# Conformer convolution and chunkwise retention block with SwiGLU and gated embedding

A Trainium2 kernel in Tile, and a series of changes to it. Each change is traced through the code, then its result is given.

The kernel walks one list of weight units, `order`; `prepare` loads each into a `raw` tile and splits it into a high and a low F32R half (`wh`/`wl`, four slots each, or rows of `early` for the first two units), and `mm3` forms every split product from three matmuls accumulated in PSUM. The mixer phase interleaves GLU blocks, depthwise convolution taps on the vector engine, rotary projections, and retention and layer-norm generators that `step()` advances. After it come the output projection with its norm, the SwiGLU feed-forward, the down projection into eight open PSUM banks, and the sigmoid-gated embedding phase that writes `out`. Large activations share nine `act` slots, half-row temporaries share three `tmp` slots, and PSUM is divided into four `ps_b` and four `ps_m` banks. The scheduler orders all of this from tile accesses: a slot is taken at the first write and returned when every access to the tile is done.

## The reference

~~~python
import jax, jax.numpy as jnp
from jax import lax
import numpy as np
D_MODEL = 1024
BATCH = 1
SEQ = 1024
DEPTH = 1
D_MIX = D_MODEL
D_CONV = D_MIX // 2
D_RET = D_MIX - D_CONV
N_RET_HEADS = 4
RET_HEAD_DIM = D_RET // N_RET_HEADS
CONV_WIDTH = 31
CHUNK = 128
D_FF = ((8 * D_MODEL // 3 + 255) // 256) * 256
D_PLE = 256
ROPE_BASE = 10000.0
EPS = 1e-6
D_IN = 2 * D_CONV + 4 * D_RET
kernel_name = "hymba_conformer_retention_block"
def rmsnorm(x, w):
    xf = x.astype(jnp.float32)
    y = xf * lax.rsqrt(jnp.mean(xf * xf, axis=-1, keepdims=True) + EPS)
    return (y * w.astype(jnp.float32)).astype(x.dtype)
def layernorm(x, w, b):
    xf = x.astype(jnp.float32)
    mu = jnp.mean(xf, axis=-1, keepdims=True)
    var = jnp.mean(jnp.square(xf - mu), axis=-1, keepdims=True)
    y = (xf - mu) * lax.rsqrt(var + EPS)
    return (y * w.astype(jnp.float32) + b.astype(jnp.float32)).astype(x.dtype)
def rotary(t, pos):
    half = t.shape[-1] // 2
    freqs = ROPE_BASE ** (-jnp.arange(half, dtype=jnp.float32) / half)
    ang = pos[:, None] * freqs[None, :]
    cos = jnp.cos(ang)[None, :, None, :]
    sin = jnp.sin(ang)[None, :, None, :]
    t1, t2 = t[..., :half], t[..., half:]
    return jnp.concatenate([t1 * cos - t2 * sin, t1 * sin + t2 * cos], axis=-1)
def conformer_conv(u_a, u_b, dw_w, dw_b, ln_w, ln_b):
    u = u_a * jax.nn.sigmoid(u_b)
    y = lax.conv_general_dilated(
        u, dw_w[:, None, :].astype(u.dtype), window_strides=(1,),
        padding=[(CONV_WIDTH - 1, 0)],
        dimension_numbers=("NWC", "WIO", "NWC"),
        feature_group_count=D_CONV)
    y = y + dw_b
    y = layernorm(y, ln_w, ln_b)
    return jax.nn.silu(y)
def chunkwise_retention(q, k, v):
    b, s, h, dh = q.shape
    nc = s // CHUNK
    log_g = jnp.log(1.0 - 2.0 ** (-5.0 - jnp.arange(h, dtype=jnp.float32)))
    idx = jnp.arange(CHUNK, dtype=jnp.float32)
    rel = idx[:, None] - idx[None, :]
    decay_in = jnp.where(rel >= 0, jnp.exp(log_g[:, None, None] * jnp.maximum(rel, 0.0)), 0.0)
    q_decay = jnp.exp(log_g[:, None] * (idx + 1.0))[None, :, :, None]
    k_decay = jnp.exp(log_g[:, None] * (CHUNK - 1.0 - idx))[None, :, :, None]
    chunk_decay = jnp.exp(log_g * CHUNK)[None, :, None, None]
    def to_chunks(t):
        return t.reshape(b, nc, CHUNK, h, dh).transpose(1, 0, 3, 2, 4)
    def step(state, qkv):
        qc, kc, vc = qkv
        scores = jnp.einsum("bhid,bhjd->bhij", qc, kc) * decay_in[None]
        inner = jnp.einsum("bhij,bhjd->bhid", scores, vc)
        cross = jnp.einsum("bhid,bhde->bhie", qc, state) * q_decay
        new_state = state * chunk_decay + jnp.einsum("bhjd,bhje->bhde", kc * k_decay, vc)
        return new_state, inner + cross
    state0 = jnp.zeros((b, h, dh, dh), jnp.float32)
    _, out = lax.scan(step, state0, (to_chunks(q), to_chunks(k), to_chunks(v)))
    return out.transpose(1, 0, 3, 2, 4).reshape(b, s, h, dh)
def retention_group(hq, hk, hv, hg):
    b, s, _ = hq.shape
    shp = (b, s, N_RET_HEADS, RET_HEAD_DIM)
    pos = jnp.arange(s, dtype=jnp.float32)
    q = rotary(hq.reshape(shp).astype(jnp.float32), pos)
    k = rotary(hk.reshape(shp).astype(jnp.float32), pos) * (RET_HEAD_DIM ** -0.5)
    v = hv.reshape(shp).astype(jnp.float32)
    o = chunkwise_retention(q, k, v)
    o = o * lax.rsqrt(jnp.mean(o * o, axis=-1, keepdims=True) + EPS)
    o = o.reshape(b, s, D_RET).astype(hg.dtype)
    return jax.nn.silu(hg) * o
def setup_inputs(seed: int = 0) -> dict:
    key = jax.random.key(seed)
    ks = jax.random.split(key, 20)
    f32 = jnp.float32
    def nrm(k, shape, scale):
        return jax.random.normal(k, shape, f32) * scale
    def gain(k, shape):
        return 1.0 + 0.01 * jax.random.normal(k, shape, f32)
    L = DEPTH
    return {
        "x": nrm(ks[0], (BATCH, SEQ, D_MODEL), 1.0),
        "p": nrm(ks[1], (DEPTH, BATCH, SEQ, D_PLE), 1.0),
        "mix_pre_norm": gain(ks[2], (L, D_MODEL)),
        "w_in": nrm(ks[3], (L, D_MODEL, D_IN), D_MODEL ** -0.5),
        "conv_dw_w": nrm(ks[4], (L, CONV_WIDTH, D_CONV), CONV_WIDTH ** -0.5),
        "conv_dw_b": nrm(ks[5], (L, D_CONV), 0.01),
        "conv_ln_w": gain(ks[6], (L, D_CONV)),
        "conv_ln_b": nrm(ks[7], (L, D_CONV), 0.01),
        "w_out": nrm(ks[8], (L, D_MIX, D_MODEL), D_MIX ** -0.5),
        "mix_post_norm": gain(ks[9], (L, D_MODEL)),
        "ffn_pre_norm": gain(ks[10], (L, D_MODEL)),
        "w_ffn_gate": nrm(ks[11], (L, D_MODEL, D_FF), D_MODEL ** -0.5),
        "w_ffn_up": nrm(ks[12], (L, D_MODEL, D_FF), D_MODEL ** -0.5),
        "w_ffn_down": nrm(ks[13], (L, D_FF, D_MODEL), D_FF ** -0.5),
        "ffn_post_norm": gain(ks[14], (L, D_MODEL)),
        "w_ple_gate": nrm(ks[15], (L, D_MODEL, D_MODEL), D_MODEL ** -0.5),
        "w_ple_proj": nrm(ks[16], (L, D_PLE, D_MODEL), D_PLE ** -0.5),
        "ple_post_norm": gain(ks[17], (L, D_MODEL)),
    }
def reference(x, p, mix_pre_norm, w_in, conv_dw_w, conv_dw_b, conv_ln_w, conv_ln_b,
              w_out, mix_post_norm, ffn_pre_norm, w_ffn_gate, w_ffn_up, w_ffn_down,
              ffn_post_norm, w_ple_gate, w_ple_proj, ple_post_norm):
    for i in range(DEPTH):
        h = rmsnorm(x, mix_pre_norm[i])
        u = h @ w_in[i]
        c0, c1 = D_CONV, 2 * D_CONV
        u_a, u_b = u[..., :c0], u[..., c0:c1]
        hq = u[..., c1:c1 + D_RET]
        hk = u[..., c1 + D_RET:c1 + 2 * D_RET]
        hv = u[..., c1 + 2 * D_RET:c1 + 3 * D_RET]
        hg = u[..., c1 + 3 * D_RET:]
        y_conv = conformer_conv(u_a, u_b, conv_dw_w[i], conv_dw_b[i], conv_ln_w[i], conv_ln_b[i])
        y_ret = retention_group(hq, hk, hv, hg)
        y = jnp.concatenate([y_conv, y_ret], axis=-1) @ w_out[i]
        x = x + rmsnorm(y, mix_post_norm[i])
        h = rmsnorm(x, ffn_pre_norm[i])
        f = (jax.nn.silu(h @ w_ffn_gate[i]) * (h @ w_ffn_up[i])) @ w_ffn_down[i]
        x = x + rmsnorm(f, ffn_post_norm[i])
        e = jax.nn.sigmoid(x @ w_ple_gate[i]) * (p[i].astype(x.dtype) @ w_ple_proj[i])
        x = x + rmsnorm(e, ple_post_norm[i])
    return x
_drawn_inputs = setup_inputs
def setup_inputs(seed=0):
    import zlib
    import numpy as np
    out = dict(_drawn_inputs(seed))
    spreads = {}
    factors = {'mix_pre_norm': 12.188,
     'conv_dw_b': 15.701,
     'conv_ln_w': 36.962,
     'conv_ln_b': 38.432,
     'mix_post_norm': 32.619,
     'ffn_pre_norm': 39.768,
     'ffn_post_norm': 175.449,
     'ple_post_norm': 200.0}
    for name, (base, spread) in spreads.items():
        noise = np.random.default_rng([zlib.crc32(name.encode()), seed]).standard_normal(out[name].shape)
        drawn = base * np.exp(spread * noise) if base else spread * noise
        out[name] = __import__('jax').numpy.asarray(drawn.astype(out[name].dtype))
    for name, factor in factors.items():
        out[name] = (out[name] * factor).astype(out[name].dtype)
    return out
~~~

## The kernel

This version passes the check below.

~~~python
import math
from contextlib import ExitStack
import concourse.bass as bass
import concourse.tile as tile
from concourse import mybir
from concourse._compat import with_exitstack
F32 = mybir.dt.float32
F32R = mybir.dt.float32r
AF = mybir.ActivationFunctionType
ALU = mybir.AluOpType
P = 128
S = 1024
D = 1024
NT = S // P
KC = D // P
HALF = 512
NC = 4
NH = 4
TAPS = 31
DFF = 2816
NM = DFF // P
EPS = 1e-6
WARM = 15
GAMMA = [1.0 - 2.0 ** (-5.0 - h) for h in range(NH)]
V_CW = 0
V_CB = NC * TAPS
V_LW = V_CB + NC
V_LB = V_LW + NC
V_MW = V_LB + NC
V_N = V_MW + KC
C_ID = 0
C_TRI = P
C_GP = 2 * P
C_GK = C_GP + NH
C_GQ = C_GK + NH
C_GQ2 = C_GQ + NH
C_MH = C_GQ2 + NH
C_N = C_MH + NT
@with_exitstack
def block_kernel(ctx: ExitStack, tc: tile.TileContext, a, out):
    nc = tc.nc
    const = ctx.enter_context(tc.tile_pool(name="const", bufs=1))
    wp = ctx.enter_context(tc.tile_pool(name="wp", bufs=4))
    io = ctx.enter_context(tc.tile_pool(name="io", bufs=3))
    act = ctx.enter_context(tc.tile_pool(name="act", bufs=9))
    sm = ctx.enter_context(tc.tile_pool(name="sm", bufs=4))
    ps_b = ctx.enter_context(tc.tile_pool(name="ps_b", bufs=4, space=bass.MemoryType.PSUM))
    ps_m = ctx.enter_context(tc.tile_pool(name="ps_m", bufs=4, space=bass.MemoryType.PSUM))
    dram = ctx.enter_context(tc.tile_pool(name="dram", bufs=1, space=bass.MemoryType.DRAM))
    def bank(pool=None):
        pool = pool or ps_m
        nm = "bb" if pool is ps_b else "mb"
        return pool.tile([P, HALF], F32, name=nm, tag=nm)
    def tmp():
        return io.tile([P, HALF], F32, name="tmp", tag="tmp", bufs=3)
    def wb_half(name, c):
        w = io.tile([P, HALF], F32, name="wbh", tag="wbh", bufs=1)
        bcast_row(w, a[name][c * HALF:(c + 1) * HALF])
        return w
    def small(n=1, name="st", bufs=6):
        return sm.tile([P, n], F32, name=name, tag=f"{name}{n}", bufs=bufs)
    def slot(dt, name):
        return act.tile([P, 4 * S], dt, name=name, tag="act")
    def rows(t):
        return [t[:, i * S:(i + 1) * S] for i in range(4)]
    def halves(t):
        return t.rearrange("p (k x) -> p k x", k=KC)
    def f32(t):
        return t.bitcast(F32)
    cst = const.tile([P, C_N], F32, name="cst")
    vec = const.tile([P, V_N], F32, name="vec")
    junk = const.tile([P, HALF], F32, name="junk")
    ssa = const.tile([P, NT], F32, name="ssa")
    ident = cst[:, C_ID:C_ID + P]
    tri = cst[:, C_TRI:C_TRI + P]
    def split(dst_hi, dst_lo, src, pool_lo=False):
        nc.scalar.copy(out=dst_hi, in_=src)
        eng = nc.gpsimd if pool_lo else nc.vector
        eng.tensor_tensor(out=dst_lo, in0=src, in1=f32(dst_hi), op=ALU.subtract)
    def mm3(ps, sh, sl, mh, ml, first, last):
        nc.tensor.matmul(ps, lhsT=sh, rhs=mh, start=first, stop=False)
        nc.tensor.matmul(ps, lhsT=sh, rhs=ml, start=False, stop=False)
        nc.tensor.matmul(ps, lhsT=sl, rhs=mh, start=False, stop=last)
    def load_split(src, dst_hi, dst_lo, pool_lo=False):
        raw = wp.tile(list(src.shape), F32, name="raw", tag="raw", bufs=2)
        nc.sync.dma_start(out=raw, in_=src)
        split(dst_hi, dst_lo, raw, pool_lo)
    order = []
    A_BLOCK = {}
    def add_block(b):
        A_BLOCK[b] = len(order)
        order.append(a["w_in"][b])
    B_, K_, Q_, G_ = 4, 12, 8, 20
    for c in range(2):
        add_block(B_ + c)
        add_block(c)
        if c == 0:
            first_v = len(order)
            order += [a["w_v"][j] for j in range(4)]
    for h in range(NH):
        add_block(K_ + h)
        add_block(Q_ + h)
        if h < 2:
            add_block(B_ + h + 2)
            add_block(h + 2)
        elif h == 2:
            add_block(G_)
    for h in range(1, NH):
        add_block(G_ + h)
    n_pool = len(order)
    first_out = len(order)
    order += [a["w_out"][c, j] for c in range(2) for j in range(4)]
    first_gate = len(order)
    for m in range(NM):
        order += [a["w_gate"][m], a["w_up"][m]]
    NPAIR = NM // 2
    first_down = len(order)
    order += [a["w_down"][c, j] for c in range(2) for j in range(NPAIR)]
    first_ple = len(order)
    order += [a["w_ple_gate"][c, j] for c in range(2) for j in range(4)]
    early = slot(F32R, "early")
    units = {}
    made = [0]
    def buffers(i):
        if i < 2:
            r = rows(early)
            return r[2 * i], r[2 * i + 1]
        return [wp.tile([P, S], F32R, name="w" + n, tag="w" + n, bufs=4) for n in "hl"]
    def prepare(upto):
        while made[0] < min(upto, len(order)):
            i = made[0]
            src = order[i]
            with tc.high_priority(offset=400 if i > 5 else 0):
                hi, lo = [b.rearrange("p (k x) -> p k x", k=src.shape[1]) for b in buffers(i)]
                if i > 1:
                    load_split(src, hi, lo, pool_lo=5 < i < n_pool)
                else:
                    for k in (slice(0, 4), slice(4, KC)):
                        load_split(src[:, k, :], hi[:, k, :], lo[:, k, :])
            units[i] = hi, lo
            made[0] += 1
    def unit(i):
        prepare(i + 4)
        return units[i]
    def rsqrt_mean(ss, n, scale, bias=EPS):
        ms = small(n, "ms")
        nc.gpsimd.tensor_scalar(out=ms, in0=ss, scalar1=scale, scalar2=bias, op0=ALU.mult, op1=ALU.add)
        r = small(n, "rs")
        nc.gpsimd.tensor_tensor(out=r, in0=ms, in1=cst[:, C_MH:C_MH + n], op=ALU.pow)
        return r
    def sumsq(src, dst):
        ss = small(1, "ss")
        nc.scalar.activation(out=dst, in_=src, func=AF.Square, accum_out=ss)
        return ss
    def to_features(src, t, dst):
        c0 = (t % 4) * P
        for g in range(2):
            ps = bank()
            for j in range(4):
                k = 4 * g + j
                nc.tensor.transpose(ps[:, j * P:(j + 1) * P], src[:, k * P:(k + 1) * P], ident)
            split(dst[0][:, 4 * g:4 * g + 4, c0:c0 + P], dst[1][:, 4 * g:4 * g + 4, c0:c0 + P],
                  ps.rearrange("p (k x) -> p k x", k=4))
    def tile_mm(ps, parts, ws, t):
        cs = slice((t % 4) * P, (t % 4 + 1) * P)
        src_hi, src_lo = parts[t // 4]
        for j in range(4):
            hi, lo = ws[j]
            for i in range(2):
                k = 2 * j + i
                mm3(ps, src_hi[:, k, cs], src_lo[:, k, cs], hi[:, i, :], lo[:, i, :], k == 0, k == KC - 1)
    def block_mm(w, src):
        hi, lo = w
        ps = bank(ps_b)
        for k in range(KC):
            mm3(ps, hi[:, k, :], lo[:, k, :], src[0][:, k, :], src[1][:, k, :], k == 0, k == KC - 1)
        return ps
    HS = [slice(0, HALF), slice(HALF, S)]
    def bcast_row(dst, src):
        nc.sync.dma_start(out=dst, in_=src.partition_broadcast(P))
    R = [slot(F32R, f"R{i}") for i in range(4)]
    A = [slot(F32, f"A{i}") for i in range(3)]
    hs = [(halves(R[0]), halves(R[1])), (halves(R[2]), halves(R[3]))]
    yc = slot(F32, "yc")
    v = halves(A[0])
    cosT, sinT, *u_rows = rows(A[1])
    kT_, qT_, kd_, sg_ = rows(A[2])
    rb = wp.tile([P, S], F32, name="rb", tag="auxh", bufs=1)
    r8 = const.tile([P, NT], F32, name="r8")
    ones = u_rows[1][:, 0:P]
    nc.gpsimd.memset(ones, 1.0)
    nc.scalar.copy(out=junk[:, 0:1], in_=ones[:, 0:1])
    warm = bank()
    for _ in range(WARM):
        nc.tensor.matmul(warm[:, 0:P], lhsT=ones, rhs=ones, start=True, stop=True)
    nc.sync.dma_start(out=vec, in_=a["vec"])
    sq = rows(A[0])
    def square(k):
        nc.scalar.activation(out=sq[k % 4], in_=rows(yc)[k % 4], func=AF.Square)
        if k % 2:
            dst = kT_ if k == 1 else qT_
            nc.gpsimd.tensor_tensor(out=dst, in0=sq[k % 4 - 1], in1=sq[k % 4], op=ALU.add)
            if k > 1:
                nc.vector.tensor_tensor(out=kT_, in0=kT_, in1=qT_, op=ALU.add)
    for k in range(KC):
        xk = rows(yc)[k % 4]
        for h_ in HS if k == 0 else [slice(0, S)]:
            nc.sync.dma_start(out=xk[:, h_], in_=a["xT"][k][:, h_])
            if k == 0 and h_ is HS[0]:
                prepare(0)
        mw = vec[:, V_MW + k:V_MW + k + 1]
        for hf in range(2):
            hi, lo = hs[hf][0][:, k, :], hs[hf][1][:, k, :]
            nc.scalar.activation(out=hi, in_=xk[:, HS[hf]], func=AF.Copy, scale=mw)
            nc.vector.scalar_tensor_tensor(out=lo, in0=xk[:, HS[hf]], scalar=mw, in1=f32(hi),
                                           op0=ALU.mult, op1=ALU.subtract)
        if k < 2:
            prepare(k + 1)
        if k > 0:
            square(k - 1)
        if k == 2:
            nc.sync.dma_start(out=cst, in_=a["cst"])
        if k > 4:
            prepare(k - 2)
    square(KC - 1)
    prepare(6)
    nc.sync.dma_start(out=cosT, in_=a["cosT"])
    nc.sync.dma_start(out=sinT, in_=a["sinT"])
    def row_scales():
        ss = bank()
        for t in range(NT):
            nc.tensor.matmul(ss[:, t:t + 1], lhsT=kT_[:, t * P:(t + 1) * P], rhs=ones[:, 0:1], start=True, stop=True)
        ms = small(NT, "ms")
        nc.vector.tensor_scalar(out=ms, in0=ss[:, 0:NT], scalar1=1.0 / D, scalar2=EPS, op0=ALU.mult, op1=ALU.add)
        nc.gpsimd.tensor_tensor(out=r8, in0=ms, in1=cst[:, C_MH:C_MH + NT], op=ALU.pow)
        for t in range(NT):
            nc.vector.tensor_scalar(out=kd_[:, t * P:(t + 1) * P], in0=ident, scalar1=r8[:, t:t + 1], scalar2=None,
                                    op0=ALU.mult)
        yield
        for hf in range(2):
            ps = bank()
            nc.tensor.matmul(ps, lhsT=ones, rhs=kd_[:, HS[hf]], start=True, stop=True)
            nc.scalar.copy(out=rb[:, HS[hf]], in_=ps)
    yrow = rows(yc) + [None] * NH
    wv = [unit(first_v + j) for j in range(4)]
    def v_tile(t):
        ps = bank(ps_m if t < 1 else ps_b)
        tile_mm(ps, hs, wv, t)
        nc.scalar.activation(out=v[:, t, :], in_=ps, func=AF.Copy, scale=r8[:, t:t + 1])
    taps = []
    chains = []
    def step(n=4):
        for _ in range(min(n, len(taps))):
            taps.pop(0)()
        for c in list(chains):
            if next(c, c) is c:
                chains.remove(c)
    def glu(c):
        u = u_rows[c % 2]
        wb_, wa = unit(A_BLOCK[B_ + c]), unit(A_BLOCK[c])
        if c == 0:
            acc = [bank(ps_b) for _ in range(4)]
            for k in range(KC):
                for n in range(4):
                    w, h_ = (wb_, wa)[n // 2], hs[n % 2]
                    mm3(acc[n], w[0][:, k, :], w[1][:, k, :], h_[0][:, k, :], h_[1][:, k, :], k == 0, k == KC - 1)
            scales = row_scales()
            next(scales)
            v_tile(0)
            next(scales, None)
        for hf in range(2):
            m = tmp()
            nc.vector.tensor_tensor(out=m, in0=acc[hf] if c == 0 else block_mm(wb_, hs[hf]), in1=rb[:, HS[hf]], op=ALU.mult)
            nc.scalar.activation(out=sg_[:, HS[hf]], in_=m, func=AF.Sigmoid)
            nc.gpsimd.tensor_tensor(out=sg_[:, HS[hf]], in0=sg_[:, HS[hf]], in1=rb[:, HS[hf]], op=ALU.mult)
            step()
        for hf in range(2):
            nc.vector.tensor_tensor(out=u[:, HS[hf]], in0=acc[2 + hf] if c == 0 else block_mm(wa, hs[hf]),
                                    in1=sg_[:, HS[hf]], op=ALU.mult)
            if hf == 0:
                step()
        def tap(s):
            j = V_CW + c * TAPS + 30 - s
            if s == 0:
                nc.vector.tensor_scalar(out=yrow[c], in0=u, scalar1=vec[:, j:j + 1],
                                        scalar2=vec[:, V_CB + c:V_CB + c + 1], op0=ALU.mult, op1=ALU.add)
            else:
                nc.vector.scalar_tensor_tensor(out=yrow[c][:, s:], in0=u[:, :S - s], scalar=vec[:, j:j + 1],
                                               in1=yrow[c][:, s:], op0=ALU.mult, op1=ALU.add)
        taps.extend((lambda s=s: tap(s)) for s in range(TAPS))
        step()
    def rotary(b, dst, then=None):
        w = unit(A_BLOCK[b])
        for hf in range(2):
            ps = block_mm(w, hs[hf])
            m1, m2 = tmp(), tmp()
            nc.vector.tensor_tensor(out=m1, in0=ps, in1=cosT[:, HS[hf]], op=ALU.mult)
            nc.vector.tensor_tensor(out=m2[0:64, :], in0=ps[64:128, :], in1=sinT[64:128, HS[hf]], op=ALU.mult)
            nc.vector.tensor_tensor(out=m2[64:128, :], in0=ps[0:64, :], in1=sinT[0:64, HS[hf]], op=ALU.mult)
            nc.gpsimd.tensor_tensor(out=dst[:, HS[hf]], in0=m1, in1=m2, op=ALU.add)
            if hf == 1 and then is not None:
                chains.append(then)
            step()
    def retention(h, kT, qT):
        hd = slice(h * P, (h + 1) * P)
        kd = kd_.rearrange("p (c x) -> p c x", c=NT)
        for hf in range(2):
            pt = bank()
            for j in range(4):
                c = 4 * hf + j
                nc.tensor.transpose(pt[:, j * P:(j + 1) * P], kT[:, c * P:(c + 1) * P], ident)
            nc.scalar.activation(out=kd[:, 4 * hf:4 * hf + 4, :], in_=pt.rearrange("p (c x) -> p c x", c=4),
                                 func=AF.Copy, scale=cst[:, C_GK + h:C_GK + h + 1])
        yield
        state = None
        ons = []
        for hf in range(2):
            st_ps = bank()
            kv_ps = bank()
            for j in range(4):
                c = 4 * hf + j
                cs = slice(c * P, (c + 1) * P)
                js = slice(j * P, (j + 1) * P)
                nc.tensor.matmul(st_ps[:, js], lhsT=kT[:, cs], rhs=qT[:, cs], start=True, stop=True)
                if c < NT - 1:
                    nc.tensor.matmul(kv_ps[:, js], lhsT=kd[:, c, :], rhs=v[:, c, hd], start=True, stop=True)
            yield
            o_ps = bank()
            ss = small(4, "so")
            for j in range(4):
                c = 4 * hf + j
                cs = slice(c * P, (c + 1) * P)
                js = slice(j * P, (j + 1) * P)
                pT = sm.tile([P, P], F32, name="pT", tag="pT", bufs=2)
                nc.vector.scalar_tensor_tensor(out=pT, in0=st_ps[:, js], scalar=cst[:, C_GP + h:C_GP + h + 1],
                                               in1=tri, op0=ALU.mult, op1=ALU.mult)
                nc.tensor.matmul(o_ps[:, js], lhsT=pT, rhs=v[:, c, hd], start=True, stop=c == 0)
                if c > 0:
                    nc.tensor.matmul(o_ps[:, js], lhsT=qT[:, cs], rhs=state, start=False, stop=True)
                if c < NT - 1:
                    new = sm.tile([P, P], F32, name="state", tag="state", bufs=2)
                    if c == 0:
                        nc.vector.tensor_copy(out=new, in_=kv_ps[:, js])
                    else:
                        nc.vector.scalar_tensor_tensor(out=new, in0=state, scalar=float(GAMMA[h] ** P),
                                                       in1=kv_ps[:, js], op0=ALU.mult, op1=ALU.add)
                    state = new
                nc.scalar.activation(out=junk[:, js], in_=o_ps[:, js], func=AF.Square, accum_out=ss[:, j:j + 1])
            ms = small(4, "ms")
            nc.gpsimd.tensor_scalar(out=ms, in0=ss, scalar1=cst[:, C_GQ2 + h:C_GQ2 + h + 1], scalar2=EPS,
                                    op0=ALU.mult, op1=ALU.add)
            r = small(4, "rs")
            nc.gpsimd.tensor_tensor(out=r, in0=ms, in1=cst[:, C_MH:C_MH + 4], op=ALU.pow)
            r2 = small(4, "r2")
            nc.gpsimd.tensor_scalar(out=r2, in0=r, scalar1=cst[:, C_GQ + h:C_GQ + h + 1], scalar2=None, op0=ALU.mult)
            on = tmp()
            for j in range(4):
                js = slice(j * P, (j + 1) * P)
                nc.scalar.activation(out=on[:, js], in_=o_ps[:, js], func=AF.Copy, scale=r2[:, j:j + 1])
            ons.append(on)
            yield
        for hf in range(2):
            pt = bank()
            for j in range(4):
                js = slice(j * P, (j + 1) * P)
                nc.tensor.transpose(pt[:, js], ons[hf][:, js], ident)
            nc.scalar.copy(out=yrow[NC + h][:, HS[hf]], in_=pt)
            yield
    def conv_norm():
        nt = u_rows + [cosT, sinT]
        for t in range(NT):
            ps = bank()
            for c in range(NC):
                nc.tensor.transpose(ps[:, c * P:(c + 1) * P], yrow[c][:, t * P:(t + 1) * P], ident)
            bs = small(6, "bs")
            nc.vector.bn_stats(out=bs, in_=ps)
            mv = small(2, "mv")
            nc.vector.bn_aggr(out=mv, in_=bs)
            r = rsqrt_mean(mv[:, 1:2], 1, 1.0)
            nc.vector.tensor_scalar(out=nt[t // 2][:, HS[t % 2]], in0=ps, scalar1=mv[:, 0:1], scalar2=r,
                                    op0=ALU.subtract, op1=ALU.mult)
            if t in (1, 3, 5):
                yield
        for hf in range(2):
            for c in range(NC):
                ps = bank()
                for t in range(4 * hf, 4 * hf + 4):
                    o = (t % 2) * HALF + c * P
                    nc.tensor.transpose(ps[:, (t % 4) * P:(t % 4 + 1) * P], nt[t // 2][:, o:o + P], ident)
                nc.scalar.activation(out=yrow[c][:, HS[hf]], in_=ps, func=AF.Silu, scale=vec[:, V_LW + c:V_LW + c + 1],
                                     bias=vec[:, V_LB + c:V_LB + c + 1])
            yield
    def gate(h, hf, late=False):
        s_ = tmp()
        nc.vector.tensor_tensor(out=s_, in0=block_mm(unit(A_BLOCK[G_ + h]), hs[hf]), in1=rb[:, HS[hf]], op=ALU.mult)
        nc.scalar.activation(out=s_, in_=s_, func=AF.Silu)
        step()
        yh = yrow[NC + h][:, HS[hf]]
        def mult():
            nc.vector.tensor_tensor(out=yh, in0=yh, in1=s_, op=ALU.mult)
        if late:
            return mult
        mult()
    def y_split(hf):
        hi, lo = hs[hf]
        for k in list(range(NC, KC)) + list(range(NC)):
            split(hi[:, k, :], lo[:, k, :], yrow[k][:, HS[hf]])
    glu(0)
    yh = slot(F32, "yh")
    yrow[NC:] = rows(yh)
    for tab in (cosT, sinT):
        nc.gpsimd.tensor_tensor(out=tab, in0=tab, in1=rb, op=ALU.mult)
    for t in range(1, NT):
        v_tile(t)
        step()
    glu(1)
    for h in range(NH):
        kT = kT_ if h < 3 else sg_
        rotary(K_ + h, kT)
        rotary(Q_ + h, qT_, retention(h, kT, qT_))
        if h < 2:
            glu(h + 2)
        elif h == 2:
            for hf in range(2):
                gate(0, hf)
    step(len(taps))
    chains.append(conv_norm())
    gate(1, 0)
    gate(2, 0)
    mult = gate(3, 0, late=True)
    gate(1, 1)
    gate(2, 1)
    mult()
    y_split(0)
    gate(3, 1)
    assert not chains and not taps
    y_split(1)
    x1_d = dram.tile([S, D], F32, name="x1_d")
    y0 = halves(A[0])
    x_rows = rows(A[1])
    *hn_rows, wb2 = rows(A[2])
    bcast_row(wb2, a["ffn_pre"])
    def half0(t, ps, dst, wb):
        nc.gpsimd.tensor_scalar(out=ssa[:, t:t + 1], in0=sumsq(ps, junk), scalar1=1.0 / D, scalar2=EPS,
                                op0=ALU.mult, op1=ALU.add)
        nc.vector.tensor_tensor(out=dst, in0=ps, in1=wb, op=ALU.mult)
    def half1(t, ps, y_, wb, x, out=None):
        ss = sumsq(ps, junk)
        d = tmp()
        nc.vector.tensor_tensor(out=d, in0=ps, in1=wb, op=ALU.mult)
        r = rsqrt_mean(ss, 1, 1.0 / D, ssa[:, t:t + 1])
        for c, s_ in enumerate((y_, d)):
            nc.vector.scalar_tensor_tensor(out=x[:, HS[c]], in0=s_, scalar=r, in1=x[:, HS[c]],
                                           op0=ALU.mult, op1=ALU.add)
            if out is not None:
                nc.sync.dma_start(out=out[:, HS[c]], in_=x[:, HS[c]])
    wb = wb_half("mix_post", 0)
    w = [unit(first_out + j) for j in range(4)]
    for t in range(NT):
        ps = bank(ps_b)
        tile_mm(ps, hs, w, t)
        half0(t, ps, y0[:, t, :], wb)
    R += [slot(F32R, "R4"), slot(F32R, "R5")]
    h2 = [(halves(R[4]), halves(R[5])), (halves(R[0]), halves(R[1]))]
    late = []
    wb = wb_half("mix_post", 1)
    w = [unit(first_out + 4 + j) for j in range(4)]
    for t in range(NT):
        ps = bank(ps_b)
        tile_mm(ps, hs, w, t)
        x1, hn = x_rows[t % 2], hn_rows[t % 3]
        nc.sync.dma_start(out=x1, in_=a["x"][t * P:(t + 1) * P, :])
        half1(t, ps, y0[:, t, :], wb, x1)
        nc.sync.dma_start(out=x1_d[t * P:(t + 1) * P, :], in_=x1)
        r = rsqrt_mean(sumsq(x1, hn), 1, 1.0 / D)
        nc.vector.scalar_tensor_tensor(out=hn, in0=x1, scalar=r, in1=wb2, op0=ALU.mult, op1=ALU.mult)
        late.append((hn, t, h2[t // 4]))
        if t > 1:
            to_features(*late.pop(0))
    A += [slot(F32, "A3"), slot(F32, "A4")]
    fr = [r for t in A for r in rows(t)]
    fr += [wp.tile([P, S], F32, name="aux" + n, tag="aux" + n, bufs=1) for n in "hl"]
    def swiglu(m, hf):
        s_ = tmp()
        nc.scalar.activation(out=s_, in_=block_mm(unit(first_gate + 2 * m), h2[hf]), func=AF.Silu)
        nc.vector.tensor_tensor(out=fr[m][:, HS[hf]], in0=block_mm(unit(first_gate + 2 * m + 1), h2[hf]),
                                in1=s_, op=ALU.mult)
    for m, hf in [(0, 0), (1, 0), (0, 1), (1, 1)] + [(m, hf) for m in range(2, NM) for hf in range(2)]:
        swiglu(m, hf)
        if late:
            to_features(*late.pop(0))
    fs = [R[4], R[5], R[0]]
    y4 = halves(slot(F32, "y4"))
    TAIL = 2
    LAG = 3
    x2 = rows(A[3]) + rows(A[4])
    for c in range(2):
        wb = wb_half("ffn_post", c)
        acc = [bank(ps_b if t % 2 else ps_m) for t in range(NT)]
        ready = []
        for j in range(NPAIR):
            s_ = rows(fs[(c * NPAIR + j) % 3])
            for i in range(2):
                split(s_[i], s_[2 + i], fr[2 * j + i])
            w = unit(first_down + c * NPAIR + j)
            ready.append((s_, w))
            def part(t, j, i):
                s_, (hi, lo) = ready[j]
                cs = slice(t * P, (t + 1) * P)
                mm3(acc[t], s_[i][:, cs], s_[2 + i][:, cs], hi[:, i, :], lo[:, i, :],
                    j == 0 and i == 0, j == NPAIR - 1 and i == 1)
            if j < NPAIR - TAIL:
                for i in range(2):
                    for t in [0, 2, 4, 6, 1, 3, 5, 7]:
                        part(t, j, i)
            if c == 1 and j == 5:
                x2T = [(halves(slot(F32R, "R6")), halves(slot(F32R, "R7")))]
                pT = rows(slot(F32R, "pT"))
                for k in range(2):
                    load_split(a["p"][k], pT[k], pT[2 + k])
        if c == 1:
            free = fs[(2 * NPAIR - 3) % 3]
            pw = [r.rearrange("p (k x) -> p k x", k=2) for r in rows(free)]
            for n in range(2):
                load_split(a["w_ple_proj"][n], pw[n], pw[2 + n])
            x2T.append(tuple(halves(r) for r in fs if r is not free))
            for t in range(NT):
                nc.sync.dma_start(out=x2[t], in_=x1_d[t * P:(t + 1) * P, :])
        for t in range(NT):
            for j in range(NPAIR - TAIL, NPAIR):
                for i in range(2):
                    part(t, j, i)
            if c == 0:
                half0(t, acc[t], y4[:, t, :], wb)
            else:
                half1(t, acc[t], y4[:, t, :], wb, x2[t])
                late.append((x2[t], t, x2T[t // 4]))
                if t > LAG - 1:
                    to_features(*late.pop(0))
    while late and late[0][1] < 4:
        to_features(*late.pop(0))
    e0 = y4
    for c in range(2):
        wb = wb_half("ple_post", c)
        w = [unit(first_ple + 4 * c + j) for j in range(4)]
        for t in range(NT):
            ts_ = slice(t * P, (t + 1) * P)
            ps = bank(ps_b)
            tile_mm(ps, x2T, w, t)
            pe = bank()
            for k in range(2):
                mm3(pe, pT[k][:, ts_], pT[2 + k][:, ts_], pw[c][:, k, :], pw[2 + c][:, k, :], k == 0, k == 1)
            if late:
                to_features(*late.pop(0))
            sg = tmp()
            nc.scalar.activation(out=sg, in_=ps, func=AF.Sigmoid)
            nc.vector.tensor_tensor(out=sg, in0=pe, in1=sg, op=ALU.mult)
            if c == 0:
                half0(t, sg, e0[:, t, :], wb)
            else:
                half1(t, sg, e0[:, t, :], wb, x2[t], out[t * P:(t + 1) * P, :])
def _constants():
    import numpy as np
    half = 64
    ex = (-np.arange(half, dtype=np.float32) / np.float32(half)).astype(np.float64)
    fr = np.power(10000.0, ex).astype(np.float32)
    ang = (np.arange(S, dtype=np.float32)[:, None] * fr[None, :]).astype(np.float64).T
    cos, sin = np.cos(ang), np.sin(ang)
    cosT = np.concatenate([cos, cos], 0).astype(np.float32)
    sinT = np.concatenate([sin, -sin], 0).astype(np.float32)
    c = np.zeros((P, C_N), np.float64)
    c[:, C_ID:C_ID + P] = np.eye(P)
    j = np.arange(P)
    c[:, C_TRI:C_TRI + P] = (j[:, None] <= j[None, :])
    scale = P ** -0.5
    for h in range(NH):
        lg = math.log(GAMMA[h])
        c[:, C_GP + h] = scale * np.exp(-lg * (j + 1))
        c[:, C_GK + h] = scale * np.exp(lg * (P - 1 - j))
        c[:, C_GQ + h] = np.exp(lg * (j + 1))
        c[:, C_GQ2 + h] = np.exp(2 * lg * (j + 1)) / P
    c[:, C_MH:C_MH + NT] = -0.5
    return c.astype(np.float32), cosT, sinT
def _layout(i):
    import numpy as np
    g = {k: np.asarray(v) for k, v in i.items()}
    def cols(w, n):
        k, m = w.shape
        return np.ascontiguousarray(w.reshape(k // P, P, m // n, n).transpose(2, 1, 0, 3))
    def pairs(w, n=2):
        k = w.shape[0]
        return np.ascontiguousarray(w.reshape(k // 256, 2, P, n, HALF).transpose(3, 0, 2, 1, 4))
    def chan(v):
        return v.reshape(NC, P).T
    cw = g["conv_dw_w"][0].T.reshape(NC, P, TAPS).transpose(1, 0, 2).reshape(P, NC * TAPS)
    vec = np.concatenate([cw, chan(g["conv_dw_b"][0]), chan(g["conv_ln_w"][0]), chan(g["conv_ln_b"][0]),
                          g["mix_pre_norm"][0].reshape(KC, P).T], 1)
    cst, cosT, sinT = _constants()
    return {
        "x": g["x"][0], "xT": g["x"][0].T.reshape(KC, P, S), "p": np.ascontiguousarray(g["p"][0, 0].T.reshape(2, P, S)), "w_in": cols(g["w_in"][0], P), "w_v": pairs(np.ascontiguousarray(g["w_in"][0][:, 2048:2560]), 1)[0],
        "vec": np.ascontiguousarray(vec),
        "w_out": pairs(g["w_out"][0]), "w_gate": cols(g["w_ffn_gate"][0], P), "w_up": cols(g["w_ffn_up"][0], P),
        "w_down": pairs(g["w_ffn_down"][0]), "w_ple_gate": pairs(g["w_ple_gate"][0]),
        "w_ple_proj": pairs(g["w_ple_proj"][0])[:, 0], "mix_post": g["mix_post_norm"][0],
        "ffn_pre": g["ffn_pre_norm"][0], "ffn_post": g["ffn_post_norm"][0], "ple_post": g["ple_post_norm"][0],
        "cst": cst, "cosT": cosT, "sinT": sinT,
    }
def kernel(**inputs):
    import numpy as np
    import concourse.bacc as bacc
    from concourse.bass_utils import run_bass_kernel_spmd
    nc = bacc.Bacc("TRN2", target_bir_lowering=False, num_devices=1)
    arrays, aps = {}, {}
    for name, v in _layout(inputs).items():
        v = np.ascontiguousarray(v)
        arrays[f"in_{name}"] = v
        aps[name] = nc.dram_tensor(f"in_{name}", v.shape, mybir.dt.from_np(v.dtype), kind="ExternalInput").ap()
    out = nc.dram_tensor("out_0", (S, D), F32, kind="ExternalOutput").ap()
    with tile.TileContext(nc) as tc:
        block_kernel(tc, aps, out)
    r = run_bass_kernel_spmd(nc, [arrays], core_ids=[0])
    return r.results[0]["out_0"].reshape(1, S, D)
~~~

## The check

Each version is built for the chip and then run in the instruction-level simulator with its race detector on. The run must end, and the outputs must be finite and agree with the reference within bounds. A version can fail by a data race (a PSUM bank conflict among them), a semaphore race, a deadlock, NaN or inf, wrong values, a read of memory that it has not written, or a refusal by the build. The simulator fills memory that was never written with NaN and refuses most reads of bytes that still belong to an earlier tile. Tile gives a tile its slot at its first write; tiles of one tag take their slots in the order in which the code first writes them, while other ready work may be reordered; a deadlock over slots is found when the kernel is built.

## Change 1, to the kernel above

~~~diff
--- before.py
+++ after.py
@@ -90,6 +90,7 @@
     def add_block(b):
         A_BLOCK[b] = len(order)
         order.append(a["w_in"][b])
+    PROJ = []
     B_, K_, Q_, G_ = 4, 12, 8, 20
     for c in range(2):
         add_block(B_ + c)
@@ -101,6 +102,8 @@
         add_block(K_ + h)
         add_block(Q_ + h)
         if h < 2:
+            PROJ.append(len(order))
+            order += [a["p"][:, :, h * HALF:(h + 1) * HALF].rearrange("k p x -> p k x")] + [a["w_ple_proj"][n] for n in range(2)]
             add_block(B_ + h + 2)
             add_block(h + 2)
         elif h == 2:
@@ -401,6 +404,21 @@
         if late:
             return mult
         mult()
+    pe_d = dram.tile([2, S, HALF], F32, name="pe_d")
+    def project(hf):
+        ph, pl = unit(PROJ[hf])
+        for n in range(2):
+            wh_, wl_ = unit(PROJ[hf] + 1 + n)
+            for t in range(4):
+                cs = slice(t * P, (t + 1) * P)
+                ps = bank(ps_b)
+                for k in range(2):
+                    mm3(ps, ph[:, k, cs], pl[:, k, cs], wh_[:, k, :], wl_[:, k, :], k == 0, k == 1)
+                o = tmp()
+                nc.scalar.copy(out=o, in_=ps)
+                nc.sync.dma_start(out=pe_d[n][(4 * hf + t) * P:(4 * hf + t + 1) * P, :], in_=o)
+                if t % 2:
+                    step()
     def y_split(hf):
         hi, lo = hs[hf]
         for k in list(range(NC, KC)) + list(range(NC)):
@@ -419,6 +437,7 @@
         rotary(K_ + h, kT)
         rotary(Q_ + h, qT_, retention(h, kT, qT_))
         if h < 2:
+            project(h)
             glu(h + 2)
         elif h == 2:
             for hf in range(2):
@@ -515,14 +534,9 @@
                         part(t, j, i)
             if c == 1 and j == 5:
                 x2T = [(halves(slot(F32R, "R6")), halves(slot(F32R, "R7")))]
-                pT = rows(slot(F32R, "pT"))
-                for k in range(2):
-                    load_split(a["p"][k], pT[k], pT[2 + k])
+                pes = [q[:, i * HALF:(i + 1) * HALF] for q in [slot(F32, "pes")] for i in range(NT)]
         if c == 1:
             free = fs[(2 * NPAIR - 3) % 3]
-            pw = [r.rearrange("p (k x) -> p k x", k=2) for r in rows(free)]
-            for n in range(2):
-                load_split(a["w_ple_proj"][n], pw[n], pw[2 + n])
             x2T.append(tuple(halves(r) for r in fs if r is not free))
             for t in range(NT):
                 nc.sync.dma_start(out=x2[t], in_=x1_d[t * P:(t + 1) * P, :])
@@ -547,9 +561,8 @@
             ts_ = slice(t * P, (t + 1) * P)
             ps = bank(ps_b)
             tile_mm(ps, x2T, w, t)
-            pe = bank()
-            for k in range(2):
-                mm3(pe, pT[k][:, ts_], pT[2 + k][:, ts_], pw[c][:, k, :], pw[2 + c][:, k, :], k == 0, k == 1)
+            pe = pes[t]
+            nc.sync.dma_start(out=pe, in_=pe_d[c][ts_, :])
             if late:
                 to_features(*late.pop(0))
             sg = tmp()
~~~

This moves the `p` by `w_ple_proj` products into a new `project`, run in the first two head iterations, parks them in DRAM tile `pe_d`, and reads them back through `pes`. Two things are to be checked: whether units prefetched by `unit` inside `project` can wait for the `wh`/`wl` slots of `ph` without a cycle, and whether `pe_d` is fully written, in matching layout, before `pes` is loaded.

Write u for `PROJ[hf]`. `unit(i)` calls `prepare(i + 4)`, so by the end of `rotary` on the Q block at u-1 the units u to u+2 are made, and the three `unit` calls in `project` add u+3, u+4 and u+5. Unit u+3 takes the Q block's pair, which fills the four `wh`/`wl` pairs with u to u+3; u+4 and u+5 sit in the two `raw` slots and wait. The `n` = 0 matmuls free u+1, and the `n` = 1 matmuls free `ph` and u+2. They read only u, u+1 and u+2, use `ps_b` banks and `tmp`, and request no `raw` slot. The wait runs one way, without a cycle.

The stores cover two `n`, two `hf` and four `t`: 16 blocks of [128, 512], all of `[2, S, HALF]`. `ph` starts at token `h * HALF`, so row `(4 * hf + t) * P` matches the load `pe_d[c][ts_, :]`, ordered after the stores by tracked accesses. `A0` to `A2` have their last reads no later than `c` = 1, `j` = 5; `R6` and `R7` take two of those slots and `pes` the third.

Verdict: it passes the check.

Result: the version passed the check.

## Change 2, on top of change 1

~~~diff
--- before.py
+++ after.py
@@ -406,9 +406,10 @@
         mult()
     pe_d = dram.tile([2, S, HALF], F32, name="pe_d")
     def project(hf):
-        ph, pl = unit(PROJ[hf])
+        prepare(PROJ[hf] + 3)
+        ph, pl = units[PROJ[hf]]
         for n in range(2):
-            wh_, wl_ = unit(PROJ[hf] + 1 + n)
+            wh_, wl_ = units[PROJ[hf] + 1 + n]
             for t in range(4):
                 cs = slice(t * P, (t + 1) * P)
                 ps = bank(ps_b)
~~~

In `project`, the calls to `unit` become one `prepare(PROJ[hf] + 3)` and direct lookups in `units`, so the function prefetches no weights beyond its own three. Two things are to be checked: whether all three `units` entries are made and still hold their `wh`/`wl` slots at their last matmul, and whether the following `glu` still gets its blocks in the order of `order`.

The last `unit` call before `project(h)` is in `rotary(Q_ + h, ...)`, whose block stands at `PROJ[h]` - 1. Its `prepare(i + 4)` makes everything through `PROJ[h]` + 2, so all three entries exist and `prepare(PROJ[hf] + 3)` adds nothing. The four `wh`/`wl` pairs then belong to the Q block and the three `PROJ` units. A pair is returned only when every access to its tile is done, which for `ph` includes the `n` = 1 matmuls. So each entry holds its pair to its last matmul, and `project` itself first-writes no `wh` or `wl`.

`prepare` walks `order` by `made[0]` and skips no index. When `project` returns, `made[0]` is `PROJ[hf]` + 3, the index that `A_BLOCK` recorded for `B_ + h + 2`. The first `unit` of `glu(h + 2)` makes that block and three more: one takes the Q block's pair, three take the `PROJ` pairs, whose matmuls are traced earlier. The second call adds one unit, which waits for a pair that `glu`'s own matmuls return without needing it. The blocks arrive in order.

Verdict: it passes the check.

Result: the version passed the check.

## Change 3, on top of change 2

~~~diff
--- before.py
+++ after.py
@@ -406,10 +406,11 @@
         mult()
     pe_d = dram.tile([2, S, HALF], F32, name="pe_d")
     def project(hf):
-        prepare(PROJ[hf] + 3)
+        prepare(PROJ[hf] + 4)
         ph, pl = units[PROJ[hf]]
         for n in range(2):
             wh_, wl_ = units[PROJ[hf] + 1 + n]
+            prepare(PROJ[hf] + 4 + n)
             for t in range(4):
                 cs = slice(t * P, (t + 1) * P)
                 ps = bank(ps_b)
@@ -438,7 +439,6 @@
         rotary(K_ + h, kT)
         rotary(Q_ + h, qT_, retention(h, kT, qT_))
         if h < 2:
-            project(h)
             glu(h + 2)
         elif h == 2:
             for hf in range(2):
~~~

This prepares one or two units further ahead inside `project` and takes the call `project(h)` out of the head loop. Two things are to be checked: whether every row of `pe_d` is written before the last phase loads it into `pes`, and whether the `PROJ` units still in `order` give back their `wh`, `wl` and `raw` slots to the blocks after them.

One line writes `pe_d`: `nc.sync.dma_start(out=pe_d[n][(4 * hf + t) * P:(4 * hf + t + 1) * P, :], in_=o)`, inside `project`. The diff removes `project(h)` from the head loop, and that was the only call. The function is still defined, but its body, with the two new `prepare` calls, never executes. Of the 16 blocks of [128, 512] in `pe_d`, none is written. The last phase still executes `nc.sync.dma_start(out=pe, in_=pe_d[c][ts_, :])` for both `c` and all eight `t`.

The `PROJ` units remain in `order`, and `prepare` makes them on its way to the later blocks. `split` writes their halves and no matmul reads them. Their `wh`, `wl` and `raw` slots are therefore returned once the subtract is done, and `glu(h + 2)` finds its blocks through `A_BLOCK`. No slot is stuck and the build completes.

At run time the first load, `pe_d[0][0:128, :]`, reads DRAM that is entirely unwritten, which the simulator fills with NaN. On a chip `pe_d` would not hold the products either, so the output would be wrong as well.

Verdict: it produces NaN or inf.

Result: the version produced NaN or inf.

~~~text
NonfiniteError: pe_d_229 has 65536 nan elements, 100%
~~~

## Change 4, on top of change 2

~~~diff
--- before.py
+++ after.py
@@ -406,10 +406,11 @@
         mult()
     pe_d = dram.tile([2, S, HALF], F32, name="pe_d")
     def project(hf):
-        prepare(PROJ[hf] + 3)
+        prepare(PROJ[hf] + 4)
         ph, pl = units[PROJ[hf]]
         for n in range(2):
             wh_, wl_ = units[PROJ[hf] + 1 + n]
+            prepare(PROJ[hf] + 4 + n)
             for t in range(4):
                 cs = slice(t * P, (t + 1) * P)
                 ps = bank(ps_b)
~~~

This makes `project` prefetch up to `PROJ[hf] + 4` before its first product and one unit further in its second pass. Two things are to be checked: whether the unit that takes over the `wh`/`wl` slots of `ph` is written only after the last matmul reading `ph`, and whether the prefetched `raw` tiles can wait for it without blocking work that `project` needs.

Write u for `PROJ[hf]`. Before `project`, `rotary` on the Q block at u-1 has made units through u+2. `prepare(PROJ[hf] + 4)` adds u+3, which takes the Q block's `wh`/`wl` pair once the rotary matmuls are done. The loop's call adds nothing at `n` = 0, and at `n` = 1 it adds u+4. The four pairs then belong to u, u+1, u+2 and u+3. Unit u+1 is read only by `n` = 0 matmuls, so its pair frees without help from u+4. The pair of `ph` counts every access as a reader, including `n` = 1 matmuls traced after the prefetch, so no new unit overwrites it before the matmuls of `t` = 3 of that pass have read it.

Of the units that `project` adds, at most two, u+3 and u+4, have `raw` tiles waiting to be split, and there are two `raw` slots. The products of `project` request no `raw`: its matmuls need u, u+1, u+2, a `ps_b` bank and a `tmp`. Each bank is returned by `nc.scalar.copy(out=o, in_=ps)` and each `o` by its store. Nothing in that chain depends on u+3 or u+4, so the prefetch waits without closing a cycle.

Verdict: it passes the check.

Result: the version passed the check.
